# A change to a kernel

A Trainium2 kernel in raw Bass. Each change is traced through the code before it is run; then its result is given, and at the end why.

## The inputs

From the reference program:

~~~python
D_MODEL = 1024
BATCH = 1
SEQ = 256
DEPTH = 1
D_MIX = D_MODEL
NSA_HEADS = 8
NSA_KV_GROUPS = 2
NSA_HEAD_DIM = 64
NSA_HPG = NSA_HEADS // NSA_KV_GROUPS
CMP_BLOCK = 32
CMP_STRIDE = 16
CMP_HIDDEN = 256
SLC_BLOCK = 64
SLC_TOPK = 8
WINDOW = 512
FORCE_SCORE = 1e4
GLA_HEADS = 4
GLA_DK = 64
GLA_DV = 128
GLA_GATE_RANK = 16
GLA_TAU = 16.0
GLA_CHUNK = 64
ROPE_THETA = 500000.0
ROT_DIM = NSA_HEAD_DIM // 4
D_FF = 2816
CONV_W = 3
EPS = 1e-6
Q_BLOCK = 64
NEG = -1e30
NSA_Q_W = NSA_HEADS * NSA_HEAD_DIM
NSA_KV_W = NSA_KV_GROUPS * NSA_HEAD_DIM
GLA_QK_W = GLA_HEADS * GLA_DK
GLA_V_W = GLA_HEADS * GLA_DV
IN_SPLITS = [NSA_Q_W, 6 * NSA_KV_W, 3 * NSA_HEADS, GLA_QK_W, GLA_QK_W, GLA_V_W, GLA_GATE_RANK, GLA_V_W]
D_IN = sum(IN_SPLITS)
GRID_W = 64
D_CONV = 1024
CONV_WIDTH = 3
N_HEADS = 8
N_KV_HEADS = 2
HEAD_DIM = 128
AXIS_DIM = HEAD_DIM // 2
ROPE_THETA_2 = 10000.0
Q_BLOCK_2 = 128
D_Q = N_HEADS * HEAD_DIM
D_KV = N_KV_HEADS * HEAD_DIM
N_GROUPS = 8
EXPERTS_PER_GROUP = 8
def setup_inputs(seed=0):
    out = dict(first_inputs(seed))
    for name, value in second_inputs(seed + 1).items():
        if name != "x":
            out[name + "_2"] = value
    return out
def setup_inputs(seed=0):
    import zlib
    import numpy as np
    out = dict(_drawn_inputs(seed))
    spreads = {}
    factors = {'nsa_q_norm': 3.837,
     'nsa_k_norm': 4.188,
     'cmp_pos_k': 5.382,
     'norm1_g_2': 2.675,
     'q_norm_g_2': 8.0,
     'k_norm_g_2': 8.0,
     'norm2_g_2': 3.097}
    for name, (base, spread) in spreads.items():
        noise = np.random.default_rng([zlib.crc32(name.encode()), seed]).standard_normal(out[name].shape)
        drawn = base * np.exp(spread * noise) if base else spread * noise
        out[name] = __import__('jax').numpy.asarray(drawn.astype(out[name].dtype))
    for name, factor in factors.items():
        out[name] = (out[name] * factor).astype(out[name].dtype)
    return out
~~~

## The kernel

This version passes the check below. Parts that the changes do not touch are left out, as marked.

~~~python
from contextlib import ExitStack
import numpy as np
import concourse.bass as bass
from concourse import mybir
F32 = mybir.dt.float32
I32 = mybir.dt.int32
U32 = mybir.dt.uint32
ALU = mybir.AluOpType
ACT = mybir.ActivationFunctionType
AX = mybir.AxisListType
P = 128
S = 256
D = 1024
KC = D // P
EPS = 1e-6
NEG = -1e30
QH, HD, G = 8, 64, 2
# ... lines 18 to 20 left out
TAU = 16.0
# ... lines 22 to 28 left out
NE, NG, EPG, DE = 64, 8, 8, 512
CAP = 32
ROUNDS = S // CAP
PAIRS = NE // 2
UNITS_PAIR = 6
# ... lines 34 to 77 left out
UNITS = ["cmp_in", "kv_tok", "q_tok", "gqk", "cmp1k", "cmp1v", "gv", "gout", "wout0", "wout1"]
U_FFN = len(UNITS)
# ... lines 80 to 84 left out
UNIT = {n: i for i, n in enumerate(UNITS)}
RING = 4
RING_SLOT = ([_u % RING for _u in range(U_FFN)] + [2 + _k % 2 for _k in range(FCH // 2)] + [0, 1, 3]
# ... lines 88 to 96 left out
PROD = {n: i for i, (n, _) in enumerate(PRODUCTS)}
BANKS = [(2 * (_i % 2), 2 * (_i % 2) + 1) for _i in range(len(PRODUCTS))]
# ... lines 99 to 126 left out
def two_blocks(nc, t, out):
    with ExitStack() as ctx:
        def sb(name, shape, dt=F32):
            return ctx.enter_context(nc.sbuf_tensor(name, shape, dt))
        def sem(name):
            return ctx.enter_context(nc.semaphore(name))
        ps = ctx.enter_context(nc.psum_tensor("ps", [P, 8, 512], F32))
        arena = sb("arena", [P, 11, 4096])
        h = sb("h", [P, 2, D])
        hT = sb("hT", [P, KC, S])
        consts = sb("consts", [P, N_KEPT])
        gcol = sb("gcol", [P, 4, KC])
        router_w = sb("router_w", [P, KC, NG + NE])
        wgate2 = sb("wgate2", [P, S])
        ssq = sb("ssq", [P, 2, 2])
        msq = sb("msq", [P, 2])
        rms = sb("rms", [P, 2])
        rstd = sb("rstd", [P, 2])
        tail = sb("tail", [P, 64])
        moe_hid = sb("moe_hid", [P, DE])
# ... lines 147 to 153 stand in the diff
        def by_pairs(z):
            return z.rearrange("p (j g d) -> p g j d", g=G, j=4)
        def gla_index(head, half):
            return (head % 2) * 4 + (head // 2) * 2 + half
        flat0 = arena[:, 0:3, :].rearrange("p a b -> p (a b)")
        flat1 = arena[:, 6:9, :].rearrange("p a b -> p (a b)")
        def carve(flat):
            at = [0]
            def take(*shape):
                n = int(np.prod(shape))
                v = flat[:, at[0]:at[0] + n]
                at[0] += n
                assert at[0] <= flat.shape[1]
                if len(shape) == 2:
                    v = v.rearrange("p (a b) -> p a b", a=shape[0])
                elif len(shape) == 3:
# ... lines 170 to 240 left out
        cbz, o2T = b1(KC, S), b1(KC, S)
# ... lines 242 to 244 left out
        mrg = xn2.rearrange("p a b -> p (a b)").rearrange("p (c s) -> p c s", c=KC)
        def down_at(i):
            place = ((arena[:, 6, :], arena[:, 7, :], flat1[:, 10240:12288], dense_slot("downA"), dense_slot("downB"),
                      dense_slot("downC"))[(0, 0, 1, 1, 2, 3, 3, 4, 4, 5, 5)[i]])
            at = (0, 1, 0, 1, 0, 0, 1, 0, 1, 0, 1)[i] * 2048
            return place[:, at:at + 2048].rearrange("p (a n) -> p a n", a=2)
        x_sums7 = [x_sum_0, z_s.rearrange("p a (b s) -> p (a b) s", s=P).rearrange("p (i c) s -> p i c s", i=2)]
        w_sum_a = xn2.rearrange("p a b -> p (a b)").rearrange("p (c n) -> p c n", c=4)
        r1_, r2_, r3_, r4_ = moe_turned[:, 0, :], moe_turned[:, 1, :], moe_hid[:], moe_y[:]
        m_tok = flat1[:, 0:2 * D].rearrange("p (a n) -> p a n", a=2)
        g_tok = cbz.rearrange("p a b -> p (a b)").rearrange("p (a n) -> p a n", a=2)
        def bank7(g, product):
            return ps[:, 4 * (g % 2) + BANK7[product], :]
        def dense_slot(name):
# ... lines 259 to 267 stand in the diff
        m1 = carve(moe_turned.rearrange("p a b -> p (a b)"))
        lg = m1(2, NG + NE)
        g8, e8 = m1(2, 8), m1(2, 8)
# ... lines 271 to 278 left out
        selw = wgate2[:].rearrange("p (a k s) -> p a k s", a=2, k=2)
        def w_sum(i, j):
            last_up = dense_slot(f"up{NPAIR - 1}")
# ... lines 282 to 288 stand in the diff
                return ps[:, ((5, 6), (7, 2))[half][c // 4] if k == 1 else 4 + 2 * half + c // 4, (c % 4) * P:(c % 4 + 1) * P]
            bank = c // 2
            return ps[:, bank, (c % 2) * S + half * P:(c % 2) * S + (half + 1) * P]
# ... lines 292 to 294 left out
        dense_used = sem("dense_used")
        moe_loaded = [sem(f"moe_loaded{i}") for i in range(NSLOT)]
# ... lines 297 to 342 left out
        acc_ready, sel_ready, selw_ready = sem("acc_ready"), sem("sel_ready"), sem("selw_ready")
        gathered, xg_ready = sem("gathered"), sem("xg_ready")
        up_half, down_half = sem("up_half"), sem("down_half")
        up_filled, silu_ready, hid_ready, hid_turned, aT_ready = (sem(n) for n in (
# ... lines 347 to 353 stand in the diff
            return t[w][:, c0:c0 + n].rearrange("(p c) n -> p c n", c=KC)
        def w_nat_view(w, c0, n):
            return t[w][:, c0:c0 + n].rearrange("(c p) n -> p c n", p=P)
        w_down = t["w_down"].rearrange("(a p) n -> p a n", p=P)
        def unit_loads(name, slot):
            full = dense_at(slot).rearrange("p (c n) -> p c n", c=KC)
            if name[:2] == "up":
                k = int(name[2:])
                up = dense_at(slot).rearrange("p (c g n) -> p c g n", c=KC, g=2)
                return [(up[:, :, g, :], w_in_view("w_up", g * FF + k * 256, 256)) for g in range(2)]
            if name[:4] == "down":
                a = {"downA": 10, "downB": 14, "downC": 18}[name]
                return [(dense_at(slot).rearrange("p (a n) -> p a n", a=4), w_down[:, a:a + 4, :])]
# ... lines 367 to 392 left out
        def _(sp):
            for half in range(2):
                sp.dma_start(h_res[:, half, :], t["x"][half * P:(half + 1) * P, :]).then_inc(x_in, 16)
            def released(u):
                return u + 1
            def static_units(lo, hi):
                for u in range(lo, hi):
                    if slot_before(u) is not None:
                        sp.wait_ge(dense_used, released(slot_before(u)))
                    for dst, src in unit_loads(UNITS[u], RING_SLOT[u]):
                        sp.dma_start(dst, src).then_inc(dense_loaded[RING_SLOT[u]], 16)
            sp.dma_start(consts[:, 0:P], t["consts"][:, 0:P]).then_inc(ident_in, 16)
            static_units(0, 1)
            sp.dma_start(consts[:, P:N_KEPT], t["consts"][:, P:N_KEPT]).then_inc(consts_in, 16)
            sp.dma_start(consts_rest, t["consts"][:, N_KEPT:N_CONST]).then_inc(consts_in, 16)
            static_units(1, U_FFN + 3)
            sp.wait_ge(hT_dve, 12)
            sp.wait_ge(hT_act, 12)
            sp.dma_start(arena[:, 6, :].rearrange("p (a n) -> p a n", a=4), w_down[:, 0:4, :]).then_inc(down_loaded, 16)
            static_units(U_FFN + 3, U_FFN + 4)
            sp.dma_start(arena[:, 7, :].rearrange("p (a n) -> p a n", a=4), w_down[:, 4:8, :]).then_inc(down_loaded, 16)
            static_units(U_FFN + 4, U_FFN + 5)
            sp.dma_start(down_at(4), w_down[:, 8:10, :]).then_inc(down_loaded, 16)
            static_units(U_FFN + 5, U_FFN + 6)
            static_units(UNIT["downA"], UNIT["downB"])
            static_units(U_FFN + 6, U_FFN + 7)
            static_units(UNIT["downB"], UNIT["downC"])
            static_units(U_FFN + 7, UNIT["downA"])
            static_units(UNIT["downC"], len(UNITS))
            def load_half(slot, pair, k):
                lo = (0, 0, 2048, 2048, 0, 2048)[k]
                src = t[("w1", "w3", "w1", "w3", "w2", "w2")[k]][2 * pair:2 * pair + 2, :, lo:lo + 2048]
                return sp.dma_start(MOE_SLOTS[slot].rearrange("p (e n) -> p e n", e=2), src.rearrange("e p n -> p e n"))
# ... lines 426 to 454 stand in the diff
            with nc.sync.If(fullest > CAP):
                with nc.sync.Fori(0, (ROUNDS - 1) * PAIRS) as i:
                    g = i % PAIRS
                    sp.wait_ge(y_filled, i + PAIRS)
                    for k in range(UNITS_PAIR):
                        load_whole(k, k, bass.ds(g * 2 + k % 2, 1)).then_inc(over_loaded, 16)
            for half in range(2):
                for n, done in ((0, out_dve), (1, out_act)):
                    sp.wait_ge(done, half + 1)
                    sp.dma_start(out[half * P:(half + 1) * P, n * 512:(n + 1) * 512], h[:, half, n * 512:(n + 1) * 512]
                                 ).then_inc(out_done, 16)
            sp.wait_ge(out_done, 64)
        @block.gpsimd
        def _(pool):
# ... lines 469 to 471 left out
            for i, n in enumerate(("attn_norm", "ffn_norm", "norm1_g_2", "norm2_g_2")):
                pool.dma_start(gcol[:, i, :], t[n].rearrange("o (p c) -> p (o c)", c=KC)).then_inc(gcol_in, 16)
# ... lines 474 to 490 left out
            pool.dma_start(router_w[:, :, 0:NG], t["w_group_2"].rearrange("(c p) n -> p c n", p=P)).then_inc(late_in, 16)
            pool.dma_start(router_w[:, :, NG:], t["w_router_2"].rearrange("(c p) n -> p c n", p=P)).then_inc(late_in, 16)
            for half in range(2):
                for n in range(2):
                    pool.wait_ge(bank_emptied_dve, emptied("D", PROD[f"wo_h{half}"], n))
                    nc.gpsimd.tensor_copy(
                        h[:, half, :].rearrange("p (c n) -> p n c", c=KC)[:, n * 64:(n + 1) * 64, :],
                        h_res[:, half, n * 512:(n + 1) * 512].rearrange("p (n c) -> p n c", c=KC)).then_inc(h_moved, 1)
        GCOL_IN, ROWS_IN, SMALL_IN, GAINS_IN, LATE_IN = 16 * 4, 16 * 9, 16 * 3, 16 * 2, 16 * 4
        @block.tensor
        def _(pe):
# ... lines 502 to 515 left out
            def wait_bank(step, bank):
                prior = earlier(step)
                if prior is not None:
                    eng = PRODUCTS[prior][1][bank]
                    pe.wait_ge(emptied_sem[eng], emptied(eng, prior, bank))
            unreleased = []
            def release_last():
                while unreleased:
                    pe.wait_ge(bank_filled, filled(unreleased.pop(0), 1))
                    pe.sem_inc(dense_used, 1)
            def part(name, xT, rows, q):
                u, step = UNIT[name], PROD[name]
# ... lines 528 to 531 left out
                at = BANKS[step][bank]
                if q % 2 == 0:
                    wait_bank(step, bank)
# ... lines 535 to 563 left out
            for c in range(KC):
                r0 = 64 * (c % 2)
                last = mm(ps[r0:r0 + 40, 1, 0:S], w[:, c, 256:296], hT[:, c, :], start=(c < 2), stop=(c >= KC - 2),
                          skip_group_check=True)
            last.then_inc(bank_filled, 1)
            pe.wait_ge(bank_filled, filled(0, 1))
            pe.sem_inc(dense_used, 1)
# ... lines 571 to 617 left out
            pe.sem_inc(dense_used, 2)
# ... lines 619 to 637 left out
            def out_of1(k):
# ... lines 639 to 643 left out
                at = (j % 2) * S
                for kb in range(2):
                    for g in range(G):
                        r, vcol = slice(HD * g, HD * g + HD), br * 256 + P + g * HD
                        last = mm(ps[r, 2, at + kb * P:at + S], zkv[:, kb, vcol:vcol + HD],
                                  pT[:, k % 2, g, kb * S:kb * P + S], start=(br == 0 and kb == 0), stop=False,
                                  skip_group_check=True)
                if br == 1:
                    r = slice(64 * (j % 2), 64 * (j % 2) + 64)
                    last = mm(ps[:, 2, at:at + S], vblk[r, :], pcT[r, j // 2, :], start=False, stop=True,
                              skip_group_check=True)
# ... lines 655 to 662 left out
            def gla_ds(odd):
                r0 = L * odd
                for hh in range(GH):
                    for half in range(2 - odd):
                        col = (hh // 2 * 2 + half) * P
                        last = mm(ps[GDK * (hh % 2):GDK * (hh % 2) + GDK, 3, col:col + P],
                                  khat[r0:r0 + L, half, hh * GDK:(hh + 1) * GDK],
                                  gv[r0:r0 + L, half, hh * GDV:(hh + 1) * GDV], start=True, stop=True,
                                  skip_group_check=True)
                last.then_inc(ds_filled, 1)
            def gla_out(e):
                r0 = GDK * e
                for n in range(4):
# ... lines 676 to 679 left out
                    for c in (2 * half, 2 * half + 1):
# ... lines 681 to 683 left out
                        last = mm(ps[t0:t0 + L, 3, col:col + P], qt[r0:r0 + GDK, hh // 2, c * L:(c + 1) * L],
                                  state[r0:r0 + GDK, hh // 2, c - 1, :], start=False, stop=(c % 2 == 1),
                                  skip_group_check=True)
# ... lines 687 to 691 left out
            def wout(half, n, gla, between=None):
                w = slot_view(UNIT[f"wout{n}"])
                at = BANKS[PROD[f"wout_h{half}"]][n]
                for c in (4, 5, 6, 7) if gla else (0, 2, 1, 3):
                    x = oT_gla[:, c - 4, :] if gla else oT_nsa[:, c, :]
                    last = mm(ps[:, at, :], x[:, half * P:(half + 1) * P], w[:, c, :], start=(c == 4), stop=(c == 3),
                              skip_group_check=True)
# ... lines 699 to 816 left out
            def ffn_up(s, loaded, k):
                slot = RING_SLOT[U_FFN + s]
                up = dense_at(slot).rearrange("p (c g n) -> p c g n", c=KC, g=2)
                pe.wait_ge(dense_loaded[slot], loaded)
                for a in range(2):
# ... lines 822 to 828 left out
                    if a == 0:
                        pe.wait_ge(ff_filled, 2 * k)
                        pe.sem_inc(dense_used, 1)
# ... lines 832 to 843 left out
            for n in range(2):
                pe.wait_ge(bank_filled, filled(PROD["wout_h1"], n))
                pe.sem_inc(dense_used, 1)
# ... lines 847 to 889 left out
            for i in range(NPAIR):
                last = down_mm(2, i, act_all[:, 2 * i + 1, 0:P], down_at(i)[:, 1, 0:512])
                if i == 1:
                    pe.wait_ge(ff_down, 2)
                    pe.sem_inc(dense_used, 1)
# ... lines 895 to 898 left out
            for n, i in enumerate((5, 6, 7, 8, 9, 10, 0, 1, 2, 3, 4)):
# ... lines 900 to 903 left out
                if i in (6, 8, 10):
                    last.then_inc(dense_used, 1)
# ... lines 906 to 969 left out
            def seven(g, x, release):
# ... lines 971 to 976 left out
                for n, product in enumerate(ORDER7):
# ... lines 978 to 991 left out
                    for c in range(4):
# ... lines 993 to 996 left out
                        last = mm(bank7(g, product), lhs, rhs, start=(c == 0 and product not in (2, 3)), stop=(c == 3),
                                  skip_group_check=True)
                        if c == 0 and product == 5:
                            release()
                        if c == 0 and product == 3:
                            pe.wait_ge(seven_filled, count7(g, ORDER7, 2))
                            pe.sem_inc(dense_used, 1)
# ... lines 1004 to 1008 left out
            def release_seven(g):
                pe.wait_ge(seven_filled, count7(g, ORDER7, 4))
                pe.sem_inc(dense_used, 1)
# ... lines 1012 to 1028 left out
            def wo(half, n):
                u, step = UNIT[f"wo{n}"], PROD[f"wo_h{half}"]
# ... lines 1031 to 1045 left out
            def logits(half, n):
# ... lines 1047 to 1052 left out
                for c in range(4 * n, 4 * n + 4):
                    last = mm(ps[:, 6 - half, 0:NG + NE], hT[:, c, half * P:(half + 1) * P], router_w[:, c, :],
                              start=(c == 0), stop=(c == KC - 1))
# ... lines 1056 to 1068 left out
            pe.sem_inc(dense_used, 1)
            wo(1, 1)
            pe.wait_ge(bank_filled, filled(PROD["wo_h1"], 1))
            pe.sem_inc(dense_used, 1)
            logits(1, 0)
            turn_h(1, 1, (4, 3))
            pe.wait_ge(assigned, 1)
# ... lines 1076 to 1093 stand in the diff
                    for k in range(4):
                        w, at = (units[2 * half + k // 2], (k % 2) * 2048 + (c % 4) * DE) if halved else (units[k], c * DE)
                        last = mm(ps[k * CAP:(k + 1) * CAP, UP, :], x[:, c, (k % 2) * CAP:(k % 2 + 1) * CAP],
                                  w[:, at:at + DE], start=(c == 0), stop=(c == KC - 1))
                last.then_inc(done, 1)
            def turn_pair(done):
                for half in range(2):
                    turn(ps[:, HT, 256 + half * P:256 + (half + 1) * P], selw[:, half, :, :].rearrange("p k s -> p (k s)"),
                         ident)
                rows = hid.rearrange("p (n m) -> p m n", m=4)
                for m in range(4):
                    last = turn(ps[:, HT, m * 64:(m + 1) * 64], rows[:, m, :], ident[0:64, 0:64])
                last.then_inc(done, 1)
            def expert_down(a, units, halved, half, done):
                for m in range(2 * half, 2 * half + 2):
                    for k in range(4):
                        w, at = (units[4 + half], (k % 2) * 2048 + (m % 2) * D) if halved else (units[4 + k % 2], m * D)
                        at += (k // 2) * 512
                        last = mm(ps[k * CAP:(k + 1) * CAP, DN, :], a[:, m * 64 + (k % 2) * CAP:m * 64 + (k % 2 + 1) * CAP],
                                  w[:, at:at + 512], start=(m == 0), stop=(m == 3))
                last.then_inc(done, 1)
            def scatter(sT, done, by_half=False):
                for half in range(2):
                    for n in range(2):
                        rows = slice(64 * n, 64 * n + 64)
                        last = mm(ps[:, 2 * half + n, :], sT[rows, half * P:(half + 1) * P], moe_y[rows, :],
# ... lines 1120 to 1131 stand in the diff
            mm(ps[:, 7, 0:NE], before, assign[:, 1, :], start=False, stop=True).then_inc(ranks_ready, 1)
            mm(ps[:, 6, NE:2 * NE], ones, assign[:, 0, :], start=True, stop=False)
            mm(ps[:, 6, NE:2 * NE], ones, assign[:, 1, :], start=False, stop=True).then_inc(ranks_ready, 1)
# ... lines 1135 to 1204 stand in the diff
            steps = [0]
            def then(ins):
                steps[0] += 1
                ins.then_inc(dve_step, 1)
# ... lines 1209 to 1215 left out
            def norm_rows(k, dst, half):
                n = 2 * k + half + 1
                col = slice(half, half + 1)
# ... lines 1219 to 1223 left out
            def norm_take(k, half=None):
                if k == 0:
                    dve.wait_ge(gcol_in, GCOL_IN)
                for c in (0, 1, 4, 5) if half is None else (0, 1, 2, 3):
                    dve.wait_ge(xT_turned, 4 * k + (c // 2 + 1 if half is None else 2 * half + 1))
                    if half is None:
                        b = ps[:, c // 2, (c % 2) * S:(c % 2 + 1) * S]
                        v.tensor_scalar(hT[:, c, :], b, gcol[:, k, c:c + 1], None, ALU.mult).then_inc(hT_dve, 1)
# ... lines 1232 to 1234 left out
            def filled_bank(name, bank):
                step = PROD[name]
                dve.wait_ge(bank_filled, filled(step, bank))
# ... lines 1238 to 1407 left out
            v.tensor_tensor(pc16, pc16, mxc.unsqueeze(2).to_broadcast([P, 16, NCMP]), ALU.subtract).then_inc(cmp_masked, 1)
# ... lines 1409 to 1423 left out
            v.tensor_tensor(pc16, pc16, wtc.unsqueeze(2).to_broadcast([P, 16, NCMP]), ALU.mult).then_inc(cmp_scaled, 1)
# ... lines 1425 to 1454 left out
            v.tensor_tensor(ogla.rearrange("p (a b) -> p a b", b=P), ogla.rearrange("p (a b) -> p a b", b=P),
                            ogla_r.unsqueeze(2).to_broadcast([P, 8, P]), ALU.mult).then_inc(gla_on, 1)
# ... lines 1457 to 1522 left out
            def sum_weights(i):
                for n, first in (("downA", 5), ("downB", 7), ("downC", 9)):
                    if i == first:
                        dve.wait_ge(dense_loaded[RING_SLOT[UNIT[n]]], dense_loads(UNIT[n]))
# ... lines 1527 to 1776 left out
            def route_half(half):
# ... lines 1778 to 1785 left out
                then(v.tensor_tensor(e.rearrange("p (a b) -> p a b", a=NG), l[:, NG:].rearrange("p (a b) -> p a b", a=NG),
                                     gohb[:, half, :].unsqueeze(2).to_broadcast([P, NG, EPG]), ALU.add))
# ... lines 1788 to 1792 left out
                v.tensor_tensor(assign[:, half, :], oh1[:, half, :], oh2[:, half, :], ALU.add).then_inc(assigned, 1)
            def slots_half(half):
                dve.wait_ge(assigned, half + 1)
# ... lines 1796 to 1809 stand in the diff
                        last = v.tensor_scalar(selw[:, half, :, k * CAP:(k + 1) * CAP], iota.unsqueeze(1).to_broadcast([P, 2, CAP]),
                                               slot[:, half, e0(k)], wmat[:, half, e0(k)], ALU.is_equal, ALU.mult)
                last.then_inc(done, 1)
# ... lines 1813 to 1815 left out
            add_last(1, 0)
            take_h(0, 5, 4)
            route_half(0)
# ... lines 1819 to 1831 stand in the diff
            dve.wait_ge(grp_exp, 2)
            v.reciprocal(pg, gsum)
            dve.wait_ge(top_exp, 1)
            then(v.tensor_scalar(den, ex, 1.0, None, ALU.add))
# ... lines 1836 to 1845 stand in the diff
            for half in range(2):
                last = v.scalar_tensor_tensor(wmat[:, half, :], oh2[:, half, :], w2t[:, half, :], oh1[:, half, :],
                                              ALU.mult, ALU.add)
            then(last)
# ... lines 1850 to 1863 stand in the diff
                dve.wait_ge(scattered, SCATTERED_FIRST)
                with nc.vector.Fori(0, (ROUNDS - 1)) as r:
                    v.tensor_scalar(slot, slot, -float(CAP), None, ALU.add).then_inc(over_slot, 1)
                    dve.wait_ge(over_slot, r + 1)
# ... lines 1868 to 1877 stand in the diff
                        v.tensor_tensor(hid, silu, ps[64:128, UP, :], ALU.mult).then_inc(hid_ready, 1)
                        dve.wait_ge(hid_turned, i + PAIRS + 1)
                        v.tensor_copy(moe_turned[:, 0, :], ps[:, HT, :]).then_inc(aT_ready, 1)
                        dve.wait_ge(y_filled, i + PAIRS + 1)
                        v.tensor_copy(moe_y[:], ps[:, DN, :]).then_inc(y_ready, 1)
                        dve.wait_ge(scattered, i + SCATTERED_FIRST + 1)
                        v.memset(tail[:, 9:10], 0.0)
            for half in range(2):
                dve.wait_ge(scattered, PAIRS + half)
                v.tensor_copy(h[:, half, 0:512], ps[:, 2 * half, :]).then_inc(out_dve, 1)
        @block.scalar
        def _(act):
# ... lines 1890 to 1895 left out
            def squares(half, n, junk, second=1):
# ... lines 1897 to 1902 left out
                else:
                    a_(rms[:, col], ssq[:, half, n:n + 1], ACT.Sqrt, scale=1.0 / D, bias=msq[:, col]).then_inc(rms_ready, 1)
            def norm_take(k, half=None):
                for c in (2, 3, 6, 7) if half is None else (4, 5, 6, 7):
                    act.wait_ge(xT_turned, 4 * k + (c // 2 + 1 if half is None else 2 * half + 2))
                    if half is None:
                        b = ps[:, c // 2, (c % 2) * S:(c % 2 + 1) * S]
                        a_(hT[:, c, :], b, ACT.Copy, scale=gcol[:, k, c:c + 1]).then_inc(hT_act, 1)
# ... lines 1911 to 1913 left out
            def filled_bank(name, bank):
                step = PROD[name]
                act.wait_ge(bank_filled, filled(step, bank))
# ... lines 1917 to 1929 left out
            a_(zkv[:, 1, :], b, ACT.Copy).then_inc(bank_emptied_act, 1)
# ... lines 1931 to 1950 left out
            for c in range(2):
                for k in range(4):
                    last = a_(khatT[:, c, k * L:(k + 1) * L], cum[:, c, k * L:(k + 1) * L], ACT.Exp,
                              scale=-1.0 / TAU, bias=blast[:, c, k:k + 1])
            last.then_inc(exps_ready, 1)
            b = filled_bank("gqk", 1)
            a_(gk.rearrange("p a b -> p (a b)"), b, ACT.Copy).then_inc(bank_emptied_act, 1)
            act.wait_ge(tile_turned, TURNED["qk"])
            a_(kT.rearrange("p a b -> p (a b)"), ps[:, 6, :], ACT.Copy).then_inc(qkT_act, 1)
            a_(qT[:, 2:4, :].rearrange("p a b -> p (a b)"), ps[:, 5, :], ACT.Copy).then_inc(qkT_act, 1)
# ... lines 1961 to 1969 left out
            def take_turned(k):
# ... lines 1971 to 1973 left out
                a_(pT[:, k % 2, 0, :], ps[:, 6, 0:384], ACT.Copy).then_inc(pT_act, 1)
            def take_out(j):
                act.wait_ge(o1, 2 * j + 2)
                r0, at = HD * (j % 2), (j % 2) * S
# ... lines 1978 to 1993 left out
            a_(gv[:, 1, :], b, ACT.Copy).then_inc(bank_emptied_act, 1)
            act.wait_ge(cmp_masked, 2)
            a_(pc.rearrange("p (x n) -> p x n", n=32)[:, :, 0:NCMP], pc.rearrange("p (x n) -> p x n", n=32)[:, :, 0:NCMP],
               ACT.Exp, scale=SC).then_inc(cmp_exp, 1)
# ... lines 1998 to 2000 left out
            a_(sil[:, 0:2, :].rearrange("p a b -> p (a b)"), b, ACT.Copy).then_inc(bank_emptied_act, 1)
            act.wait_ge(tile_turned, TURNED["probs"])
            a_(pcT.rearrange("p a b -> p (a b)"), ps[:, 6, :], ACT.Copy).then_inc(pcT_ready, 1)
# ... lines 2004 to 2013 left out
            a_(sil[:, 2:4, :].rearrange("p a b -> p (a b)"), b, ACT.Copy).then_inc(bank_emptied_act, 1)
# ... lines 2015 to 2035 left out
            def ffn_step(k, s):
                for a in range(2):
                    act.wait_ge(ff_filled, 2 * k + a + 1)
                    act.wait_ge(ff_act, 2 * k + 1)
                    for g in range(2):
                        c = 2 * k + a + g * FCH
                        a_(conv_y[:, a, g, :], ps[:, 2 * s + a, g * S:(g + 1) * S], ACT.Identity,
                           scale=prm[:, 1, bass.ds(c, 1)], bias=prm[:, 1, bass.ds(c + 44, 1)]
# ... lines 2044 to 2061 left out
            def empty2(name, bank):
                b = filled_bank(name, bank)
                m = int(name[-1])
                if name in ("q0", "q1"):
                    a_(z2[:, 1, 512 * m:512 * (m + 1)], b, ACT.Copy).then_inc(bank_emptied_act, 1)
                elif name == "kv2":
                    a_(z2[:, 1, 1024:1280], b[:, 0:256], ACT.Copy)
                    a_(v2[:, 1, :], b[:, 256:512], ACT.Copy).then_inc(bank_emptied_act, 1)
# ... lines 2070 to 2074 left out
            for kind, a, q in SCHEDULE2:
                if kind == "part":
# ... lines 2077 to 2085 left out
                    if a[:2] == "cx" and q == 3:
# ... lines 2087 to 2090 left out
                        for c in range(4):
                            last = a_(z_s[:, c, :], u_s[:, c, :], ACT.Copy,
                                      scale=prm[:, 1, 96 + 4 * m + c:97 + 4 * m + c])
# ... lines 2094 to 2100 left out
                else:
# ... lines 2102 to 2111 left out
                    if k >= 2:
                        i = k - 2
                        act.wait_ge(o2, i + 1)
                        a_(o2T[:, i, :], ps[:, 7, (i % 2) * S:(i % 2 + 1) * S], ACT.Copy).then_inc(o2T_ready, 1)
            def gate(g):
# ... lines 2117 to 2119 left out
                a_(r1_, bank7(g, 1), ACT.Copy).then_inc(seven_copied, 1)
# ... lines 2121 to 2131 left out
            for k, (half, n, bank) in enumerate(((0, 0, 0), (1, 1, 1), (0, 1, 4), (1, 0, 7))):
                act.wait_ge(m_turned, k + 1)
                a_(mrg[:, 4 * n:4 * n + 4, half * P:(half + 1) * P], ps[:, bank, :].rearrange("p (c s) -> p c s", c=4),
                   ACT.Copy).then_inc(mrg_ready, 1)
# ... lines 2136 to 2138 left out
            def take_h(half, n, bank):
                lo = 2 * n * half
                act.wait_ge(h_turned, 2 * half + n + 1)
                a_(hT[:, 4 * n + lo:4 * n + 4, half * P:(half + 1) * P],
                   ps[:, bank, lo * P:512].rearrange("p (c s) -> p c s", s=P), ACT.Copy).then_inc(hT_act, 1)
# ... lines 2144 to 2149 left out
            last_squares(1, 1)
            take_h(1, 1, 3)
            act.wait_ge(top_diff, 1)
            for half in range(2):
# ... lines 2154 to 2174 stand in the diff
                    a_(silu, ps[0:64, UP, :], ACT.Silu).then_inc(silu_ready, 1)
                act.wait_ge(scattered, (ROUNDS - 1) * PAIRS + SCATTERED_FIRST)
            for half in range(2):
                act.wait_ge(scattered, PAIRS + half)
                a_(h[:, half, 512:1024], ps[:, 2 * half + 1, :], ACT.Copy).then_inc(out_act, 1)
SHAPES = {
# ... lines 2181 to 2187 left out
    "w1_2": (NE, P, KC * DE), "w3_2": (NE, P, KC * DE), "w2_2": (NE, P, (DE // P) * D),
# ... lines 2189 to 2204 left out
~~~

## The check

Each version is built for the chip and then run in the instruction-level simulator with its race detector on. The run must end, and the outputs must be finite and agree with the reference within bounds. A version can fail by a data race, a semaphore race, a deadlock, NaN or inf, wrong values, a read of memory that it has not written, or a refusal by the build. The simulator fills memory that was never written with NaN and refuses most reads of bytes that still belong to an earlier tile. The race detector takes semaphore waits and drains, with what follows from them, as order. Queue order serves between TensorE's matmuls and transposes, except in the row-tile case below; on another engine it does not order a compute instruction's write after an earlier compute instruction's read, whatever the distance. It also counts as data races, when nothing orders them, two engines on one PSUM bank and 32-partition quadrant, reads included; two matmuls from different row tiles of one tiling mode into one bank and quadrant; and two Pool instructions in which different Q7 cores both read or both write the same 16 partitions, the cores being counted from each operand's start partition. A wait on an engine's compute instruction covers its earlier compute instructions. Most reads of SBUF or PSUM bytes last written under another tensor's name are refused, padding included.

## Change 1, to the kernel above

~~~diff
--- before.py
+++ after.py
@@ -147,7 +147,7 @@
         moe_turned = sb("moe_turned", [P, 2, 512])
         moe_y = sb("moe_y", [P, 512])
         route = sb("route", [P, 2 * NE * 2 + 1])
-        sel_first = sb("sel_first", [P, 2, P])
+        sel = sb("sel", [P, 2, 2 * CAP])
         def const(name, rows=P):
             lo, hi = CONST_AT[name]
             return consts[0:rows, lo:hi] if hi <= N_KEPT else consts_rest[0:rows, lo - N_KEPT:hi - N_KEPT]
@@ -259,9 +259,15 @@
             return dense_at(RING_SLOT[UNIT[name]])
         MOE_SLOTS = [arena[:, i, :] for i in (0, 1, 2, 4, 5, 6, 7, 9, 10, 8, 3)]
         NSLOT = len(MOE_SLOTS)
+        SLOTS_EVEN, SLOTS_ODD = (1, 2, 3, 0, 4, 5), (6, 7, 8, 0, 9, 10)
+        def moe_slot(p, k):
+            return ((SLOTS_EVEN if p else (0, 1, 2, 3, 4, 5)), SLOTS_ODD)[p % 2][k]
+        def moe_turn(p, k):
+            at = moe_slot(p, k)
+            return sum(moe_slot(q, j) == at for q in range(p + 1) for j in range(UNITS_PAIR))
         HALVED = (0, PAIRS - 1)
-        xg = [hT[:, :, b * P:(b + 1) * P] for b in range(2)]
-        sel = [sel_first, router_w[:].rearrange("p c n -> p (c n)")[:, 0:2 * P].rearrange("p (a s) -> p a s", a=2)]
+        LOOPED = range(1, PAIRS - 1)
+        xg = hT[:, :, 0:2 * CAP]
         kept = carve(route)
         slot, wmat = kept(2, NE), kept(2, NE)
         cmax = kept(1).bitcast(I32)
@@ -282,7 +288,7 @@
             return last_up[:, j * 512:(j + 1) * 512] if i % 2 else (moe_turned[:, 0, :], moe_turned[:, 1, :], moe_hid[:])[j]
         u2, u3 = moe_y[:], moe_hid[:]
         silu, hid = moe_hid[64:128, :], moe_hid[0:64, :]
-        aT, selwT = moe_turned[:, :, 0:256], moe_turned[:, :, 256:512]
+        aT, selwT = moe_turned[:, 0, 0:256], moe_turned[:, 0, 256:512]
         UP, GT, DN, HT = 4, 5, 6, 7
         def norm_bank(k, c, half):
             if k:
@@ -347,7 +353,7 @@
             "up_filled", "silu_ready", "hid_ready", "hid_turned", "aT_ready"))
         y_filled, y_ready, scattered = sem("y_filled"), sem("y_ready"), sem("scattered")
         over_slot, over_loaded = sem("over_slot"), sem("over_loaded")
-        SEL_FIRST, SCATTERED_FIRST = PAIRS // 2 + 1, PAIRS + 1
+        SEL_FIRST, SCATTERED_FIRST = PAIRS + 1, PAIRS + 1
         out_dve, out_act = sem("out_dve"), sem("out_act")
         block = ctx.enter_context(nc.Block())
         def w_in_view(w, c0, n):
@@ -426,29 +432,31 @@
             def load_whole(slot, k, expert):
                 src = t[("w1", "w1", "w3", "w3", "w2", "w2")[k]][expert, :, :]
                 return sp.dma_start(MOE_SLOTS[slot], src.rearrange("o p n -> p (o n)"))
-            def moe_wait(unit):
-                if unit < 3:
+            def moe_wait(pair, k):
+                at = moe_slot(pair, k)
+                if moe_turn(pair, k) > 1:
+                    prior, j = next((q, j) for q in (pair, pair - 1, pair - 2) for j in range(UNITS_PAIR)
+                                    if (q, j) != (pair, k) and moe_slot(q, j) == at)
+                    if prior in HALVED:
+                        sp.wait_ge((up_half, up_half, up_filled, up_filled, down_half, y_filled)[j], prior + 1)
+                    else:
+                        sp.wait_ge((up_filled, up_filled, up_filled, up_filled, y_filled, y_filled)[j], prior + 1)
+                elif at < 3:
                     sp.wait_ge(attn2_done, 1)
-                elif unit in (5, 6):
+                elif at in (5, 6):
                     sp.wait_ge(m_turned, 4)
-                elif unit == NSLOT - 1:
+                elif at == NSLOT - 1:
                     sp.wait_ge(gathered, 1)
-                elif unit < NSLOT:
-                    sp.wait_ge(dense_used, released(UNIT[{3: "wao0", 4: "wao1", 7: "wo0", 8: "wo1", 9: "wo1"}[unit]]))
                 else:
-                    pair, k = divmod(unit - NSLOT, UNITS_PAIR)
+                    sp.wait_ge(dense_used, released(UNIT[{3: "wao0", 4: "wao1", 7: "wo0", 8: "wo1", 9: "wo1"}[at]]))
+            for pair in range(PAIRS):
+                for k in (0, 1, 2, 4, 5, 3) if pair in (1, 2) else range(UNITS_PAIR):
+                    moe_wait(pair, k)
                     if pair in HALVED:
-                        sp.wait_ge((up_half, up_half, up_filled, up_filled, down_half, y_filled)[k], pair + 1)
+                        load = load_half(moe_slot(pair, k), pair, k)
                     else:
-                        sp.wait_ge((up_filled, up_filled, up_filled, up_filled, y_filled, y_filled)[k], pair + 1)
-            for unit in range(PAIRS * UNITS_PAIR):
-                moe_wait(unit)
-                pair, k = divmod(unit, UNITS_PAIR)
-                if pair in HALVED:
-                    load = load_half(unit % NSLOT, pair, k)
-                else:
-                    load = load_whole(unit % NSLOT, k, slice(2 * pair + k % 2, 2 * pair + k % 2 + 1))
-                load.then_inc(moe_loaded[unit % NSLOT], 16)
+                        load = load_whole(moe_slot(pair, k), k, slice(2 * pair + k % 2, 2 * pair + k % 2 + 1))
+                    load.then_inc(moe_loaded[moe_slot(pair, k)], 16)
             sp.wait_ge(slots_ready, 1)
             fullest = nc.sync.value_load(cmax[0:1, 0:1], min_val=0, max_val=S)
             sp.wait_ge(scattered, SCATTERED_FIRST)
@@ -1076,18 +1084,12 @@
             mm(ps[:, 6, 0:NE], before, assign[:, 0, :], start=True, stop=True).then_inc(ranks_ready, 1)
             logits(1, 1)
             hview = h.rearrange("p a (c n) -> p a c n", c=KC)
-            def gather_slice(s, bank):
-                for i in range(4):
-                    c = 4 * (s % 2) + i
-                    for half in range(2):
-                        last = mm(ps[:, bank, i * P:(i + 1) * P], hview[:, half, c, :], sel[s // 2 % 2][:, half, :],
-                                  start=(half == 0), stop=(half == 1))
-                last.then_inc(gathered, 1)
-            def gather_first(s, half):
-                for i in range(4):
-                    last = mm(ps[:, 2 + s, i * P:(i + 1) * P], hview[:, half, 4 * s + i, :], sel[0][:, half, :],
-                              start=(half == 0 and i == 0), stop=(half == 1), skip_group_check=True)
-                if half:
+            def gather_pair(bank, halves=(0, 1)):
+                for c in range(KC):
+                    for half in halves:
+                        last = mm(ps[:, bank, c * 2 * CAP:(c + 1) * 2 * CAP], hview[:, half, c, :], sel[:, half, :],
+                                  start=(half == 0 and (len(halves) == 2 or c == 0)), stop=(half == 1), skip_group_check=True)
+                if halves[-1]:
                     last.then_inc(gathered, 1)
             def expert_up(x, units, halved, half, done):
                 for c in range(4 * half, 4 * half + 4):
@@ -1120,12 +1122,11 @@
                                   start=False, stop=False, skip_group_check=True)
                     if half or by_half:
                         last.then_inc(done, 1)
-            def wait_unit(unit):
-                pe.wait_ge(moe_loaded[unit % NSLOT], 16 * (unit // NSLOT + 1))
+            def wait_unit(p, k):
+                pe.wait_ge(moe_loaded[moe_slot(p, k)], 16 * moe_turn(p, k))
             pe.wait_ge(sel_ready, 1)
             pe.wait_ge(h_moved, 2)
-            for s in range(2):
-                gather_first(s, 0)
+            gather_pair(2, (0,))
             mm(ps[:, 7, 0:NE], ones, assign[:, 0, :], start=True, stop=False)
             mm(ps[:, 0, :], ident, h_res[:, 0, 0:512], start=True, stop=False, skip_group_check=True)
             pe.wait_ge(assigned, 2)
@@ -1135,70 +1136,84 @@
             mm(ps[:, 1, :], ident, h_res[:, 0, 512:1024], start=True, stop=False, skip_group_check=True)
             pe.wait_ge(sel_ready, 2)
             pe.wait_ge(h_moved, 4)
-            for s in range(2):
-                gather_first(s, 1)
-            for p in range(PAIRS):
-                units = [MOE_SLOTS[(UNITS_PAIR * p + k) % NSLOT] for k in range(UNITS_PAIR)]
+            gather_pair(2, (1,))
+            def pair_step(p):
+                units = [MOE_SLOTS[moe_slot(p, k)] for k in range(UNITS_PAIR)]
                 halved = p in HALVED
-                x = xg[p // 2 % 2][:, :, (p % 2) * 64:(p % 2 + 1) * 64]
                 for half in range(2):
-                    if halved:
-                        wait_unit(UNITS_PAIR * p + 2 * half)
-                        wait_unit(UNITS_PAIR * p + 2 * half + 1)
-                    elif not half:
-                        for k in range(4):
-                            wait_unit(UNITS_PAIR * p + k)
+                    for k in (2 * half, 2 * half + 1) if halved else range(0 if half else 4):
+                        wait_unit(p, k)
                     if p and not half:
                         pe.wait_ge(hid_ready, p)
-                    if p % 2 == 0:
-                        pe.wait_ge(xg_ready, p + 1 + half if p else 2)
-                    expert_up(x, units, halved, half, (up_half, up_filled)[half])
+                    if not half:
+                        pe.wait_ge(xg_ready, p + 2)
+                    expert_up(xg, units, halved, half, (up_half, up_filled)[half])
                     if p and half == (p < PAIRS - 1):
                         pe.wait_ge(y_ready, p)
-                        scatter(selwT[:, (p - 1) % 2, :], scattered)
+                        scatter(selwT, scattered)
                 if p == 0:
                     for n in range(2):
                         rows = h[:, 1, :].rearrange("p (c n) -> p n c", c=KC)[:, n * 64:(n + 1) * 64, :]
                         mm(ps[:, 2 + n, :], ident, rows, start=True, stop=False, skip_group_check=True)
                     pe.wait_ge(slots_ready, 1)
-                if p + 2 < PAIRS:
-                    if p % 2 == 0:
-                        pe.wait_ge(sel_ready, p // 2 + 3)
+                if p + 1 < PAIRS:
+                    pe.wait_ge(sel_ready, p + 3)
                     pe.wait_ge(xg_ready, p + 2)
-                    gather_slice(p + 2, GT)
+                    gather_pair(GT)
                 pe.wait_ge(selw_ready, p + 1)
                 pe.wait_ge(hid_ready, p + 1)
                 turn_pair(hid_turned)
                 pe.wait_ge(aT_ready, p + 1)
                 for half in range(2):
-                    if halved:
-                        wait_unit(UNITS_PAIR * p + 4 + half)
-                    elif not half:
-                        wait_unit(UNITS_PAIR * p + 4)
-                        wait_unit(UNITS_PAIR * p + 5)
-                    expert_down(aT[:, p % 2, :], units, halved, half, (down_half, y_filled)[half])
+                    for k in (4 + half,) if halved else range(4, 4 if half else 6):
+                        wait_unit(p, k)
+                    expert_down(aT, units, halved, half, (down_half, y_filled)[half])
+            def pair_turn(p, i):
+                units = [MOE_SLOTS[moe_slot(p, k)] for k in range(UNITS_PAIR)]
+                def loaded(k):
+                    step = moe_turn(p + 2, k) - moe_turn(p, k)
+                    pe.wait_ge(moe_loaded[moe_slot(p, k)], i * (16 * step) + 16 * moe_turn(p, k))
+                for k in range(4):
+                    loaded(k)
+                pe.wait_ge(hid_ready, i * 2 + p)
+                pe.wait_ge(xg_ready, i * 2 + (p + 2))
+                expert_up(xg, units, False, 0, up_half)
+                expert_up(xg, units, False, 1, up_filled)
+                pe.wait_ge(y_ready, i * 2 + p)
+                scatter(selwT, scattered)
+                pe.wait_ge(sel_ready, i * 2 + (p + 3))
+                gather_pair(GT)
+                pe.wait_ge(selw_ready, i * 2 + (p + 1))
+                pe.wait_ge(hid_ready, i * 2 + (p + 1))
+                turn_pair(hid_turned)
+                pe.wait_ge(aT_ready, i * 2 + (p + 1))
+                loaded(4)
+                loaded(5)
+                expert_down(aT, units, False, 0, down_half)
+                expert_down(aT, units, False, 1, y_filled)
+            pair_step(0)
+            with nc.tensor.Fori(0, len(LOOPED) // 2) as i:
+                pair_turn(1, i)
+                pair_turn(2, i)
+            pair_step(PAIRS - 1)
             pe.wait_ge(y_ready, PAIRS)
-            scatter(selwT[:, (PAIRS - 1) % 2, :], scattered, by_half=True)
+            scatter(selwT, scattered, by_half=True)
             fullest = nc.tensor.value_load(cmax[0:1, 0:1], min_val=0, max_val=S)
             with nc.tensor.If(fullest > CAP):
                 with nc.tensor.Fori(0, (ROUNDS - 1) * PAIRS) as i:
                     pe.wait_ge(sel_ready, i + SEL_FIRST + 1)
-                    for c in range(KC):
-                        for half in range(2):
-                            last = mm(ps[:, GT, c * 64:(c + 1) * 64], hview[:, half, c, :], sel[0][:, half, 0:64],
-                                      start=(half == 0), stop=(half == 1))
-                    last.then_inc(gathered, 1)
+                    gather_pair(GT)
                     pe.wait_ge(over_loaded, i * 96 + 96)
-                    pe.wait_ge(xg_ready, i + PAIRS + 1)
-                    expert_up(xg[0], MOE_SLOTS, False, 0, up_half)
-                    expert_up(xg[0], MOE_SLOTS, False, 1, up_filled)
+                    pe.wait_ge(xg_ready, i + PAIRS + 2)
+                    expert_up(xg, MOE_SLOTS, False, 0, up_half)
+                    expert_up(xg, MOE_SLOTS, False, 1, up_filled)
                     pe.wait_ge(hid_ready, i + PAIRS + 1)
                     turn_pair(hid_turned)
                     pe.wait_ge(aT_ready, i + PAIRS + 1)
-                    expert_down(aT[:, 0, :], MOE_SLOTS, False, 0, down_half)
-                    expert_down(aT[:, 0, :], MOE_SLOTS, False, 1, y_filled)
+                    expert_down(aT, MOE_SLOTS, False, 0, down_half)
+                    expert_down(aT, MOE_SLOTS, False, 1, y_filled)
                     pe.wait_ge(y_ready, i + PAIRS + 1)
-                    scatter(selwT[:, 0, :], scattered)
+                    scatter(selwT, scattered)
         @block.vector
         def _(dve):
             v = nc.vector
@@ -1796,14 +1811,14 @@
                 dve.wait_ge(ranks_ready, half + 1)
                 then(v.scalar_tensor_tensor(slot[:, half, :], ps[:, 6 + half, 0:NE], 1.0, assign[:, half, :], ALU.add, ALU.mult))
             iota = const("slot_iota")
-            def choose(e0, n, buf, done, halves=(0, 1)):
+            def choose(e0, done, halves=(0, 1)):
                 for half in halves:
-                    for k in range(n):
-                        last = v.tensor_scalar(sel[buf][:, half, k * CAP:(k + 1) * CAP], iota, slot[:, half, e0(k)],
+                    for k in range(2):
+                        last = v.tensor_scalar(sel[:, half, k * CAP:(k + 1) * CAP], iota, slot[:, half, e0(k)],
                                                rstd[:, half:half + 1], ALU.is_equal, ALU.mult)
                 last.then_inc(done, 1)
-            def quad(q):
-                return lambda k: slice(4 * q + k, 4 * q + k + 1)
+            def experts(p):
+                return lambda k: slice(2 * p + k, 2 * p + k + 1)
             def weigh(e0, done):
                 for half in range(2):
                     for k in range(2):
@@ -1819,13 +1834,13 @@
             add_last(1, 1)
             take_h(1, 4, 2)
             slots_half(0)
-            choose(quad(0), 4, 0, sel_ready, (0,))
+            choose(experts(0), sel_ready, (0,))
             norm_rows(3, None, 1)
             route_half(1)
             v.tensor_scalar(ngm, g8[:, :, 0:1], -1.0, None, ALU.mult)
             v.tensor_tensor(dv, e8[:, :, 1:2], e8[:, :, 0:1], ALU.subtract).then_inc(top_diff, 1)
             slots_half(1)
-            choose(quad(0), 4, 0, sel_ready, (1,))
+            choose(experts(0), sel_ready, (1,))
             dve.wait_ge(ranks_ready, 3)
             then(v.tensor_reduce(cmax_f, ps[:, 6, NE:2 * NE], AX.X, ALU.max))
             v.tensor_copy(cmax, cmax_f).then_inc(slots_ready, 1)
@@ -1836,10 +1851,10 @@
             then(v.reciprocal(rden, den))
             then(v.tensor_tensor(w1t, pg, rden, ALU.mult))
             then(v.tensor_tensor(w2t, w1t, ex, ALU.mult))
-            dve.wait_ge(gathered, 2)
-            v.tensor_tensor(xg[0][:, 4:8, :], ps[:, 3, :].rearrange("p (c s) -> p c s", c=4),
-                            gcol[:, 3, 4:8].unsqueeze(2).to_broadcast([P, 4, P]), ALU.mult).then_inc(xg_ready, 1)
-            choose(quad(1), 4, 1, sel_ready)
+            dve.wait_ge(gathered, 1)
+            v.tensor_tensor(xg[:, 4:8, :], ps[:, 2, 256:512].rearrange("p (c s) -> p c s", c=4),
+                            gcol[:, 3, 4:8].unsqueeze(2).to_broadcast([P, 4, 2 * CAP]), ALU.mult).then_inc(xg_ready, 1)
+            choose(experts(1), sel_ready)
             for half in range(2):
                 last = v.tensor_scalar(oh1[:, half, :], oh1[:, half, :], w1t[:, half, :], None, ALU.mult)
             then(last)
@@ -1850,14 +1865,14 @@
             dve.wait_ge(slots_ready, 1)
             fullest = nc.vector.value_load(cmax[0:1, 0:1], min_val=0, max_val=S)
             for p in range(PAIRS):
-                if p % 2 == 0 and p + 4 < PAIRS:
-                    dve.wait_ge(gathered, p + 2)
-                    choose(quad(p // 2 + 2), 4, p // 2 % 2, sel_ready)
-                weigh(lambda k: slice(2 * p + k, 2 * p + k + 1), selw_ready)
+                if p and p + 1 < PAIRS:
+                    dve.wait_ge(gathered, p + 1)
+                    choose(experts(p + 1), sel_ready)
+                weigh(experts(p), selw_ready)
                 dve.wait_ge(silu_ready, p + 1)
                 v.tensor_tensor(hid, silu, ps[64:128, UP, :], ALU.mult).then_inc(hid_ready, 1)
                 dve.wait_ge(hid_turned, p + 1)
-                v.tensor_copy(moe_turned[:, p % 2, :], ps[:, HT, :]).then_inc(aT_ready, 1)
+                v.tensor_copy(moe_turned[:, 0, :], ps[:, HT, :]).then_inc(aT_ready, 1)
                 dve.wait_ge(y_filled, p + 1)
                 v.tensor_copy(moe_y[:], ps[:, DN, :]).then_inc(y_ready, 1)
             with nc.vector.If(fullest > CAP):
@@ -1868,10 +1883,10 @@
                     v.memset(tail[:, 9:10], 0.0)
                     with nc.vector.Fori(0, PAIRS) as g:
                         i = r * PAIRS + g
-                        choose(lambda k: bass.ds(g * 2 + k, 1), 2, 0, sel_ready)
+                        choose(lambda k: bass.ds(g * 2 + k, 1), sel_ready)
                         weigh(lambda k: bass.ds(g * 2 + k, 1), selw_ready)
                         dve.wait_ge(gathered, i + PAIRS + 1)
-                        v.tensor_tensor(xg[0][:, :, 0:64], ps[:, GT, :].rearrange("p (c s) -> p c s", c=KC),
+                        v.tensor_tensor(xg, ps[:, GT, :].rearrange("p (c s) -> p c s", c=KC),
                                         gcol[:, 3, :].unsqueeze(2).to_broadcast([P, KC, 64]), ALU.mult).then_inc(xg_ready, 1)
                         dve.wait_ge(silu_ready, i + PAIRS + 1)
                         dve.wait_ge(selw_ready, i + PAIRS + 1)
@@ -2154,21 +2169,19 @@
                 a_(gexp[:, half, :], lg[:, half, 0:NG], ACT.Exp, bias=ngm[:, half, :],
                    accum_out=gsum[:, half, :]).then_inc(grp_exp, 1)
             a_(ex, dv, ACT.Exp).then_inc(top_exp, 1)
-            def take_slice(s, bank):
-                act.wait_ge(gathered, s + 1)
-                for i in range(4):
-                    c = 4 * (s % 2) + i
-                    last = a_(xg[s // 2 % 2][:, c, :], ps[:, bank, i * P:(i + 1) * P], ACT.Copy, scale=gcol[:, 3, c:c + 1])
+            def take_pair(p, bank, n):
+                act.wait_ge(gathered, p + 1)
+                for c in range(n):
+                    last = a_(xg[:, c, :], ps[:, bank, c * 2 * CAP:(c + 1) * 2 * CAP], ACT.Copy, scale=gcol[:, 3, c:c + 1])
                 last.then_inc(xg_ready, 1)
-            take_slice(0, 2)
+            take_pair(0, 2, 4)
             act.wait_ge(slots_ready, 1)
             fullest = nc.scalar.value_load(cmax[0:1, 0:1], min_val=0, max_val=S)
             for p in range(PAIRS):
                 act.wait_ge(up_filled, p + 1)
                 a_(silu, ps[0:64, UP, :], ACT.Silu).then_inc(silu_ready, 1)
-                if p + 2 < PAIRS:
-                    act.wait_ge(xg_ready, p + 2)
-                    take_slice(p + 2, GT)
+                if p + 1 < PAIRS:
+                    take_pair(p + 1, GT, KC)
             with nc.scalar.If(fullest > CAP):
                 with nc.scalar.Fori(0, (ROUNDS - 1) * PAIRS) as i:
                     act.wait_ge(up_filled, i + PAIRS + 1)
~~~

### Trace

1. Hunks in order.
- `sel_first` [P,2,128] becomes `sel` [P,2,64], single-buffered.
- New `moe_slot`, `moe_turn`, `LOOPED`; `xg` becomes one view `hT[:, :, 0:64]`.
- `aT`, `selwT` become single views of `moe_turned[:, 0]`.
- `SEL_FIRST` goes from 17 to 33.
- SP: `moe_wait(pair, k)` searches for the prior user of a slot; the load order changes for pairs 1 and 2.
- PE: `gather_pair` writes eight 64-column blocks into one bank; the first gather uses bank 2 only, no longer banks 2 and 3.
- PE: `wait_unit(p, k)`, `pair_step`, and `pair_turn` in a `Fori` of 15 trips; the overflow wait on `xg_ready` moves by one.
- DVE: `choose` works per pair; the first evacuation reads `ps[:, 2, 256:512]` after `gathered >= 1`.
- ACT: `take_pair`; `take_pair(0, 2, 4)` reads bank 2, columns 0:256.

2. Slots. Pair 0 uses 0,1,2,3,4,5. Odd pairs use 6,7,8,0,9,10. Even pairs from 2 use 1,2,3,0,4,5. Slot 0 is pair 0 k0, then k3 of every later pair.

3. Does the `next(...)` search find the true earlier user? It visits q = pair, pair-1, pair-2.
- No pair names a slot twice, so q = pair never matches.
- Pair 1 k3 (slot 0, turn 2): prior is (0,0), halved, wait `up_half >= 1`.
- Pair 2 k0 (slot 1): prior (0,1), `up_half >= 1`. k1 (slot 2): (0,2), `up_filled >= 1`. k2 (slot 3): (0,3), `up_filled >= 1`. k4: (0,4), `down_half >= 1`. k5: (0,5), `y_filled >= 1`. k3: (1,3), `up_filled >= 2`.
- Pair 31 k0 (slot 6): prior (29,0), `up_filled >= 30`. k3: (30,3), `up_filled >= 31`.
Each wait is on the matmul that last reads the slot. First-use waits are keyed by slot number as before: pair 1 k4 is slot 9 (`wo1`), k5 is slot 10 (`gathered >= 1`). Under the new count `gathered >= 1` is the whole first gather.

4. Can SP and PE block each other? SP stops at pair p k3 until `up_filled >= p`. That needs the up units of pair p-1, all issued earlier. Units k4, k5 of pair p follow and wait on `y_filled >= p-1`, which needs only older loads. For pair 1, k5 waits `gathered >= 1` and k3 waits `up_half >= 1`; both depend on pair 0 alone. No cycle arises.

5. Loop counts in `loaded`. For p=1, k0: turns are 1 at pair 1 and 2 at pair 3, so step 1; i=14 is pair 29, value 16·15. For k3: turn is p+1, step 2; pair 29 gives 16·(28+2) = 480 = 16·30. For p=2, k0 (slot 1): pair 0 counts one, pair 2 is turn 2, pair 30 is turn 16 = 14+2. For p=2, k2 (slot 3): likewise 2, then +1. One load per slot is in flight at a time, so each multiple of 16 names one DMA.

6. Counters.
- `sel_ready`: 1 and 2 for the halves of pair 0, 3 for pair 1, then q+2 for pair q, up to 33 at pair 31. PE waits p+3 before gathering p+1; `SEL_FIRST` = 33 fits.
- `gathered`: p+1 after pair p, 32 in all; the overflow wait `i + PAIRS + 1` fits.
- `xg_ready`: two increments for pair 0 (DVE, ACT), and PE waits for 2, never 1. Pair p gives p+2, 33 in all; the overflow wait `i + PAIRS + 2` fits.
- `scattered`: 30 in the loop, 1 in `pair_step(31)`, 2 by half: 33.

7. Single buffers.
- `sel`: `choose(experts(1))` follows `gathered >= 1`; in the loop `choose(p+1)` follows `gathered >= p+1`, the gather that read `sel` last.
- `xg`: `take_pair(p+1)` waits `gathered >= p+2`, and that gather follows `expert_up` of pair p on PE; it also follows `up_filled >= p+1` on ACT.
- Bank GT: the gather of p+1 comes after `xg_ready >= p+2`, waited at the top of `pair_turn`.
- `moe_turned[:, 0]`: the copy for pair p waits `hid_turned >= p+1`. On PE `turn_pair` of p follows `expert_down` of p-1 and `scatter(selwT)` for p-1, so the wait covers both readers. In `pair_step(31)` the scatter runs at half 0, also before the turn.
All four close on those waits.

8. Written-bits in `gather_pair(2, (0,))`: `start` is set only at c=0, clearing bank 2; blocks 1 to 7 overwrite. The `(1,)` call accumulates, and the matmuls between go to banks 7, 0, 6, 1. With both halves each block finishes before the next `start`. The values are right.

9. Who reads bank 2 after the first gather? Before the change ACT read bank 2 (`take_slice(0, 2)`) and DVE read bank 3. Now:
- DVE: `dve.wait_ge(gathered, 1)`, then `v.tensor_tensor(xg[:, 4:8, :], ps[:, 2, 256:512]...)`.
- ACT: `act.wait_ge(gathered, p + 1)` with p=0, then four `a_(xg[:, c, :], ps[:, bank, c*64:(c+1)*64], ...)` over columns 0:256.
Both cover all 128 partitions of bank 2, so all four quadrants are shared.

10. Does anything order the two? ACT's last waits before its read are `top_diff >= 1` and `gathered >= 1`. `top_diff` is raised before `slots_half(1)`, well ahead of the DVE read. `gathered` comes from PE after `sel_ready >= 2`, also raised before the DVE read. So DVE's read is not ordered before ACT's. DVE's waits before its read are `ranks_ready`, `grp_exp >= 2`, `top_exp >= 1` and `gathered >= 1`. `top_exp` is raised by `a_(ex, dv, ACT.Exp)`, the instruction just before `take_pair(0, 2, 4)`, so it does not cover the copies. The `then(...)` steps use `dve_step`, on DVE's own instructions. Neither engine waits on `xg_ready` here; the lines between 1831 and 1845 and from 2152 to 2174 are all printed. The Trainium skill, page "PSUM — Partial Sum Buffer", states that a ScalarE read and a VectorE read of one bank and quadrant collide even on disjoint columns, and the check counts such a pair as a data race.

11. Remaining places. PE's later write `ps[:, 2 + n, :]` follows `xg_ready >= 2`, which covers both reads. The removed `act.wait_ge(xg_ready, p + 2)` is replaced by `gathered >= p+2`, which PE raises after waiting `xg_ready >= p+2`. SBUF shrinks by 512 bytes per partition. Register-valued waits inside `Fori` have the form `i * const + const`; the Trainium skill does not say anything that would refuse them.

12. Weighing. Slots, counts, accumulation flags and single buffers close. The pair of reads of bank 2 in steps 9 and 10 has no order on any schedule, and it occurs at the first gather, before the new loop runs. The forecast is a data race of the PSUM bank kind between ACT's `take_pair(0, 2, 4)` and DVE's read of `ps[:, 2, 256:512]`.

Verdict before the run: it fails with a data race (chance of passing: 4 in 100).

### Result

The version failed with a data race.

~~~text
PsumBankConflict: PSUM bank conflict (core 0): Activation READ(ps) and the earlier DVE READ(ps) both use PSUM bank 2, partitions 0-31, and nothing orders them: the earlier instruction is DVE instruction #663 and engine Activation is only synchronized with DVE instructions through #655.
Prior Instruction I-4013 : DVE TensorTensor wait:S[gathered]>=1 out=[dt.float32@hT_set+1024:[[2048, 128], [256, 4], [1, 64]]] in=[dt.float32@ps_set+1280:[[4096, 128], [1, 256]], dt.float32@gcol_set+28:[[32, 128], [1, 4], [0, 64]]] op=AluOpType.mult  update:S[xg_ready]++1
Current Instruction I-5162 : ACT Activation wait:S[gathered]>=1 out=[dt.float32@hT_set:[[2048, 128], [1, 64]]] in=[dt.float32@ps_set+1024:[[4096, 128], [1, 64]], 0, dt.float32@gcol_set+24:[[32, 128], [1, 1]], 0] func=ActivationFunctionType.Copy 
~~~

## Trying a fix

Steps 9 and 10 found this fault: DVE's #663 reads `ps[:, 2, 256:512]` (offset 1280), ACT's first `take_pair(0, 2, 4)` copy reads from 1024, both after `gathered >= 1`; ACT covers DVE only through #655. An ACT wait on DVE's `xg_ready` increment supplies the order.

~~~diff
--- before.py
+++ after.py
@@ -2175,4 +2175,5 @@
                     last = a_(xg[:, c, :], ps[:, bank, c * 2 * CAP:(c + 1) * 2 * CAP], ACT.Copy, scale=gcol[:, 3, c:c + 1])
                 last.then_inc(xg_ready, 1)
+            act.wait_ge(xg_ready, 1)
             take_pair(0, 2, 4)
             act.wait_ge(slots_ready, 1)
~~~

Only DVE's read can raise `xg_ready` to 1 before ACT's copies, since ACT's own increment follows the new wait. DVE needs `grp_exp` and `top_exp`, both raised by ACT earlier, so no cycle arises. Totals stay at two for pair 0 and 33 in all. Later ACT reads use bank 5, where DVE's main loop reads none. The build already passed; what remains is a fault in the looped pairs that the early stop hid. Chance of passing: 85 in 100.

The patched version passed the check.

The run confirms that the added wait removes the conflict; it does not show that the overflow branch ran, and the patched version was not run on a chip. The patch cures the fault and gives up the overlap of the two reads. In the forecast, "Later ACT reads use bank 5" is false: `a_(silu, ps[0:64, UP, :]` reads bank 4, which DVE also reads, on partitions 64 to 127 and after `silu_ready`.

## Why change 1 failed

The deciding rule is in the check and in the Trainium skill, page "PSUM — Partial Sum Buffer": two engines on one bank and quadrant at the same time collide, read against read included, and the check asks for an order between them. Before the change each reader had its own bank, so no wait between them was needed.

A chip could be harmed too (not run): the unordered reads can overlap, and for that the page reports `PSUM_COLLISION`, status 1004 and mostly wrong read data.

The trace in hindsight. Steps 9 and 10 decided it, and both hold on the fault. One sentence of step 4 does not hold for pairs 1 and 2: the load order `(0, 1, 2, 4, 5, 3)` puts k4 and k5 before k3, and k4 waits on `dense_used` in pair 1 and on `down_half >= 1` in pair 2, as step 3 says, not on `y_filled`. Its conclusion stands, since those waits need only pair 0 and the work before it, and k3 then needs only the loads of pairs 0 and 1, all issued earlier. The counts recompute: `sel_ready` 33, `gathered` 32, `xg_ready` 33, `scattered` 33, slot 0 at pair 29 is 16·30 = 480, and `sel` saves 512 bytes per partition. Step 10's remark on `then(...)` rested partly on left-out lines of that helper. Step 11 took the register-valued waits in `Fori` to be allowed, and the patched version keeps them and passed. The trace named no second fault, and the run showed none.

To carry over. When a change packs PSUM results from two banks into one, list every engine that empties that bank. If ScalarE and VectorE both read it after the same producer semaphore, disjoint columns do not separate them; check for separate banks or quadrants, or for waits that order the two reads, directly or through another engine.
